# A change to a kernel

A Trainium2 kernel in Tile. Each change is traced through the code before it is run; then its result is given, and at the end why.

## The inputs

From the reference program:

~~~python
D_MODEL = 1024
BATCH = 1
SEQ = 1024
DEPTH = 1
HEAD_DIM = 64
SSM_WIDTH = 3 * D_MODEL // 8
FFT_WIDTH = D_MODEL // 4
ATT_WIDTH = D_MODEL - SSM_WIDTH - FFT_WIDTH
SSM_GROUP = 16
SSM_GROUPS = SSM_WIDTH // SSM_GROUP
SSM_STATE = 64
FFT_HEADS = FFT_WIDTH // HEAD_DIM
N_Q_HEADS = ATT_WIDTH // HEAD_DIM
N_KV_HEADS = 2
GQA_GROUP = N_Q_HEADS // N_KV_HEADS
KV_WIDTH = N_KV_HEADS * HEAD_DIM
IN_WIDTH = SSM_WIDTH + FFT_WIDTH + ATT_WIDTH + 2 * KV_WIDTH
WINDOW = 128
BLOCK = 128
KV_SPAN = 3 * BLOCK
D_FF = ((8 * D_MODEL // 3 + 255) // 256) * 256
DT_MIN = 1e-3
DT_MAX = 1e-1
RMS_EPS = 1e-6
NEG_INF = -1e30
N_BRANCHES = 4
BRANCH_WIDTH = D_MODEL // N_BRANCHES
LRU_CONV = 4
LRU_BLOCKS = 8
LRU_BLOCK = BRANCH_WIDTH // LRU_BLOCKS
LRU_C = 8.0
POOL_WINDOWS = (2, 4, 8, 16)
POOL_GROUP = BRANCH_WIDTH // len(POOL_WINDOWS)
HGRN_HEADS = 4
HGRN_DK = BRANCH_WIDTH // HGRN_HEADS
HGRN_DV = BRANCH_WIDTH // HGRN_HEADS
HGRN_CHUNK = 64
SCONV_WIDTH = 3
D_FF_2 = 4 * D_MODEL
def setup_inputs(seed=0):
    out = dict(first_inputs(seed))
    for name, value in second_inputs(seed + 1).items():
        if name != "x":
            out[name + "_2"] = value
    return out
def setup_inputs(seed=0):
    import zlib
    import numpy as np
    out = dict(_drawn_inputs(seed))
    spreads = {}
    factors = {'lam_re': 200.0,
     'conv_b': 8.0,
     'lru_b_a_2': 64.0,
     'lru_b_x_2': 30.236,
     'hgrn_norm_2': 14.111,
     'lam_im': 64.0,
     'log_dt': 45.984,
     'b_re': 45.0,
     'b_im': 46.184,
     'c_re': 44.528,
     'c_im': 43.184,
     'lru_conv_b_2': 4.29,
     'pool_scale_2': 3.91}
    for name, (base, spread) in spreads.items():
        noise = np.random.default_rng([zlib.crc32(name.encode()), seed]).standard_normal(out[name].shape)
        drawn = base * np.exp(spread * noise) if base else spread * noise
        out[name] = jnp.asarray(drawn.astype(out[name].dtype))
    for name, factor in factors.items():
        out[name] = (out[name] * factor).astype(out[name].dtype)
    return out
~~~

## The kernel

This version passes the check below. Parts that the changes do not touch are left out, as marked.

~~~python
import math
from contextlib import ExitStack
import numpy as np
import concourse.bacc as bacc
import concourse.bass as bass
import concourse.tile as tile
from concourse import mybir
from concourse.bass_utils import run_bass_kernel_spmd
F32 = mybir.dt.float32
F32R = mybir.dt.float32r
I32 = mybir.dt.int32
BF16 = mybir.dt.bfloat16
AF = mybir.ActivationFunctionType
ALU = mybir.AluOpType
PSUM = bass.MemoryType.PSUM
DRAM = bass.MemoryType.DRAM
P = 128
T = 1024
H = 512
KT = 8
EPS = 1e-6
NG = 24
MAGIC = 12582912.0
# ... lines 24 to 31 left out
PC = {}
# ... lines 33 to 42 left out
NPC = _n
class K:
    pass
def drive(*streams):
    live = [[g, float(n), 0.0, None] for g, n in streams]
    while live:
# ... lines 49 to 51 left out
        try:
            c = next(s[0])
        except StopIteration:
            live.remove(s)
            continue
        if callable(c):
            s[3] = c
        else:
            s[2] += c
def finish(gen):
    drive((gen, 1.0))
class Tagged:
    def __init__(self, pool, bufs):
        self.pool, self.bufs = pool, bufs
    def tile(self, shape, dt, tag, name):
        return self.pool.tile(shape, dt, tag=tag, bufs=self.bufs[tag], name=name)
class Cut:
    def __init__(self, t):
        self.t, self.n = t, 0
    def tile(self, shape, dt, tag=None, name=None):
        o, self.n = self.n, self.n + shape[1]
        t = self.t[:, o:o + shape[1]]
        return t if dt == F32 else t.bitcast(dt)
    def next(self, n):
        return lambda: self.tile([P, n], F32)
def rr(ap):
    return ap.bitcast(F32)
class Weights:
    AHEAD = 1
    def __init__(self, k, src, n, first=0):
        self.k, self.src, self.n = k, src, n
        self.loaded = self.pos = first
        self.parts = {}
    def _prep(self, i, room=None):
        nc, pool = self.k.nc, self.k.wp
        r = pool.tile([P, KT, P], F32, tag="raw", bufs=2, name=f"wraw{i}")
        nc.sync.dma_start(out=r, in_=self.src[i])
        if room:
            hi, lo = (room(F32R).rearrange("p (m c) -> p m c", c=P) for _ in range(2))
        else:
            hi = pool.tile([P, KT, P], F32R, tag="whi", bufs=3, name=f"whi{i}")
            lo = pool.tile([P, KT, P], F32R, tag="wlo", bufs=3, name=f"wlo{i}")
        nc.scalar.copy(hi, r)
        nc.vector.tensor_tensor(out=lo, in0=r, in1=rr(hi), op=ALU.subtract)
        self.parts[i] = (hi, lo)
    def next(self, n=1, room=None):
        while self.loaded < min(self.pos + n + self.AHEAD, self.n):
            self._prep(self.loaded, room if self.pos + 2 <= self.loaded < self.pos + n else None)
            self.loaded += 1
        out = [self.parts.pop(self.pos + j) for j in range(n)]
        self.pos += n
        return out if n > 1 else out[0]
def mm3(nc, ps, rhs, halves, first=True, last=True):
    cut = lambda h: h if isinstance(h, slice) else S2H[h]
    n = len(rhs)
    for i, (wh, wl, xh, xl) in enumerate(rhs):
        a, z = first and i == 0, last and i == n - 1
        for h in halves:
            nc.tensor.matmul(ps(h), lhsT=wh, rhs=xh[:, cut(h)], start=a, stop=False)
        for h in halves:
            nc.tensor.matmul(ps(h), lhsT=wh, rhs=xl[:, cut(h)], start=False, stop=False)
        for h in halves:
            nc.tensor.matmul(ps(h), lhsT=wl, rhs=xh[:, cut(h)], start=False, stop=z)
def lin(k, ps, wsub, act, halves=(0, 1)):
    hi, lo = wsub
    mm3(k.nc, ps,
        [(hi[:, i], lo[:, i], act[0][i], act[1][i]) for i in range(KT)], halves)
def new_act(k):
    hi = [k.ap.tile([P, T], F32R, tag=f"ah{i}", name=f"acth{i}") for i in range(KT)]
    lo = [k.ap.tile([P, T], F32R, tag=f"al{i}", name=f"actl{i}") for i in range(KT)]
    return hi, lo
def split(k, hi, lo, x):
    k.nc.scalar.copy(hi, x)
    k.nc.vector.tensor_tensor(out=lo, in0=x, in1=rr(hi), op=ALU.subtract)
def rsqrt(V, r, ms, t):
    M, Ad = ALU.mult, ALU.add
    V.tensor_scalar(out=r.bitcast(I32), in0=ms.bitcast(I32), scalar1=-0.5, scalar2=float(0x5F3759DF), op0=M, op1=Ad)
    for _ in range(3):
        newton(V, r, ms, t)
def newton(V, r, ms, t):
    M, Ad = ALU.mult, ALU.add
    V.scalar_tensor_tensor(out=t, in0=r, scalar=-0.5, in1=r, op0=M, op1=M)
    V.tensor_tensor(out=t, in0=t, in1=ms, op=M)
    V.scalar_tensor_tensor(out=r, in0=t, scalar=1.5, in1=r, op0=Ad, op1=M)
def row_rstd(k, srcs):
    nc, V = k.nc, k.nc.vector
    n = len(srcs)
    st = k.sm.tile([P, 4, 2], F32, tag="st", bufs=4, name="st")
    ss, ms, r, t = (st[:, j, 0:n] for j in range(4))
    for j, s in enumerate(srcs):
        nc.scalar.activation(k.bd["junk"](), s, AF.Square, accum_out=ss[:, j:j + 1])
    nc.scalar.activation(t, ss, AF.Sqrt, scale=1.0 / T, bias=k.eps)
    V.tensor_scalar(out=ms, in0=ss, scalar1=1.0 / T, scalar2=EPS, op0=ALU.mult, op1=ALU.add)
    V.reciprocal(out=r, in_=t)
    newton(V, r, ms, t)
    return r
def post_pair(k, ys, xs, gg, dst):
    nc, V = k.nc, k.nc.vector
    r = row_rstd(k, ys)
    for j, y in enumerate(ys):
        V.scalar_tensor_tensor(out=y, in0=y, scalar=r[:, j:j + 1], in1=gg, op0=ALU.mult, op1=ALU.mult)
        V.tensor_tensor(out=y, in0=y, in1=xs[j], op=ALU.add)
        nc.sync.dma_start(out=dst[j], in_=y)
def scaled_T(k, ys, ps_of):
    nc = k.nc
    r = row_rstd(k, ys)
    dg = []
    for j in range(2):
        dg.append(k.bd["dg"]())
        nc.scalar.mul(dg[j], k.ident, r[:, j:j + 1])
    for q in range(2):
        ps = ps_of()
        for i in range(4):
            kt = 4 * q + i
            for j in range(2):
                nc.tensor.matmul(ps[:, i, j * P:(j + 1) * P], lhsT=ys[j][:, kt * P:(kt + 1) * P], rhs=dg[j], start=True, stop=True)
        for i in range(4):
            yield 4 * q + i, ps[:, i]
def pre_pair(k, ys, pr, A, sh, act):
    nc, V = k.nc, k.nc.vector
    o = slice(pr * 256, pr * 256 + 256)
    for kt, ps in scaled_T(k, ys, lambda: k.pmm.tile([P, 4, 256], F32, tag="pmm", name="ps_tr")):
        hi, lo = act[0][kt][:, o], act[1][kt][:, o]
        a = A[:, kt:kt + 1]
        if sh is None:
            nc.scalar.activation(hi, ps, AF.Copy, scale=a)
            V.scalar_tensor_tensor(out=lo, in0=ps, scalar=a, in1=rr(hi), op0=ALU.mult, op1=ALU.subtract)
        else:
            u = k.bd["u"]()
            nc.scalar.activation(u, ps, AF.Identity, scale=a, bias=sh[:, kt:kt + 1])
            split(k, hi, lo, u)
class Boundary:
    def __init__(self, k, src, dst, gg, A, sh, act):
        self.k, self.src, self.dst, self.gg_row, self.A, self.sh, self.act = k, src, dst, gg, A, sh, act
        self.xs = {}
    def load(self, tt):
        if tt < 8:
            self.xs[tt] = self.k.bd["xl"]()
            self.k.nc.sync.dma_start(out=self.xs[tt], in_=self.src[tt])
    def start(self):
        self.gg = self.k.bd["gg"]()
        self.k.nc.sync.dma_start(out=self.gg, in_=self.gg_row)
        self.load(0)
        self.load(1)
    def row(self, Y, tt):
# ... lines 197 to 199 left out
        elif tt % 2:
            t = (tt - 1, tt)
        else:
            return
        ys = [Y[i] for i in t]
        post_pair(k, ys, [self.xs[i] for i in t], self.gg, [self.dst[i] for i in t])
        for i in t:
            self.load(i + 2)
        if self.act is not None:
            pre_pair(k, ys, tt // 2, self.A, self.sh, self.act)
def rows(k, parts, lhs, tt, ps, start=True, stop=True):
    nc = k.nc
    o = slice(tt * P, (tt + 1) * P)
    n = len(parts)
    for i in range(n):
        a, z = start and i == 0, stop and i == n - 1
        wh, wl = (a_.rearrange("p m c -> p (m c)") for a_ in parts[i])
        xh, xl = (a_[:, o] for a_ in lhs[i])
        for c in range(2):
            nc.tensor.matmul(ps[c], lhsT=xh, rhs=wh[:, S2H[c]], start=a, stop=False)
        for c in range(2):
            nc.tensor.matmul(ps[c], lhsT=xh, rhs=wl[:, S2H[c]], start=False, stop=False)
        for c in range(2):
            nc.tensor.matmul(ps[c], lhsT=xl, rhs=wh[:, S2H[c]], start=False, stop=z)
def rows_sum(k, ps, y, first):
    for c in range(2):
        o = y[:, S2H[c]]
        if first:
            k.nc.scalar.copy(o, ps[c])
        else:
            k.nc.vector.tensor_tensor(out=o, in0=o, in1=ps[c], op=ALU.add)
def row_halves(k):
    return [k.psm.tile([P, H], F32, tag="psm", name="ps_row") for _ in range(2)]
def row_pair(k):
    p = k.pmm.tile([P, T], F32, tag="pmm", name="ps_rows")
    return [p[:, S2H[c]] for c in range(2)]
def rows_group(k, w, lhs, Y, first, bnd=None, n_early=0):
    n = len(lhs)
    parts = w.next(n, k.bd["spare"] if n > 2 else None)
    if bnd is not None:
        bnd.start()
    early = {}
    for tt in range(n_early):
        early[tt] = (row_halves if tt < 2 else row_pair)(k)
        rows(k, parts[:2], lhs[:2], tt, early[tt], stop=False)
    for tt in range(8):
        if tt in early:
            ps = early[tt]
            rows(k, parts[2:], lhs[2:], tt, ps, start=False)
        else:
            ps = row_halves(k)
            rows(k, parts, lhs, tt, ps)
        rows_sum(k, ps, Y[tt], first)
        if bnd is not None:
            bnd.row(Y, tt)
def halves(k, w, act, n=2):
    ws = w.next(n)
    ps = [[k.psm.tile([P, H], F32, tag="psm", name="ps_half") for _ in range(2)] for _ in range(n)]
    for o, h in ((slice(0, 512), 0), (slice(512, 768), 1), (slice(768, 1024), 1)):
        for t in range(n):
            lin(k, lambda _: ps[t][h][:, o.start - h * H:o.stop - h * H], ws[t], act, (o,))
    return ps
def ffn(k, w, n_groups, up, bnd):
    Y = [k.t4.tile([P, T], F32, tag="y4", bufs=KT, name=f"y{m}") for m in range(8)]
    pend = None
    for G in range(n_groups):
        g = [tuple(k.t4.tile([P, T], F32R, tag="g4", bufs=8, name=n) for n in ("ghi", "glo")) for _ in range(2)]
        up(G, g)
        if pend is not None and G < n_groups - 1:
            rows_group(k, w, pend, Y, G == 1)
            pend = None
        pend = (pend or []) + g
    rows_group(k, w, pend, Y, False, bnd, 3)
def ffn1(k, w, act, bnd):
# ... lines 274 to 288 left out
    def up(G, g):
        for j in range(2):
            f = 2 * G + j
            cg, cv = (k.t4.tile([P, T], F32, tag="c4", bufs=4, name=n) for n in ("cg", "cv"))
            if f == 0:
                pg, pv = halves(k, w, act)
            else:
                pg, pv = ([k.pmm.tile([P, T], F32, tag="pmm", name=n)] for n in ("ps_g", "ps_v"))
# ... lines 297 to 304 left out
def ffn2(k, w, act, bnd):
    nc, V = k.nc, k.nc.vector
    def up(G, g):
        first = halves(k, w, act) if G == 0 else None
        for j in range(2):
            r = k.t4.tile([P, T], F32, tag="c4", bufs=4, name="rl")
            if G == 0:
                ps = first[j]
            else:
                ps = [k.pmm.tile([P, T], F32, tag="pmm", name="ps_u")]
# ... lines 315 to 321 left out
def gemv1(k, i, r):
    nc = k.nc
    nc.sync.dma_start(out=r, in_=k.A["wa"][i])
    nc.vector.tensor_tensor_reduce(out=r, in0=r, in1=k.crow, scale=1.0, scalar=0.0, op0=ALU.mult, op1=ALU.add,
                                   accum_out=k.mod[:, i:i + 1])
def mod_rest(k, room):
    V = k.nc.vector
    for i in range(16, 48):
        gemv1(k, i, room(i))
        yield 1.0
    V.tensor_tensor(out=k.mod[:, 16:48], in0=k.mod[:, 16:48], in1=k.pcall("b_ada")[:, 16:48], op=ALU.add)
    V.tensor_tensor(out=k.cols[:, 8:16], in0=modcol(k, 2), in1=k.pcall("g_post_mix"), op=ALU.mult)
    V.scalar_tensor_tensor(out=k.cols[:, 16:24], in0=modcol(k, 4), scalar=1.0, in1=k.pcall("g_pre_ffn"), op0=ALU.add, op1=ALU.mult)
    V.tensor_tensor(out=k.cols[:, 24:32], in0=modcol(k, 5), in1=k.pcall("g_post_ffn"), op=ALU.mult)
    for j, o in ((0, 8), (1, 24)):
        k.nc.sync.dma_start(out=k.rows[j:j + 1].rearrange("a (m p) -> p (a m)", p=P), in_=k.cols[:, o:o + 8])
def modcol(k, i):
    return k.mod[:, 8 * i:8 * i + 8]
def small_exp(k, pool, x, shape, tag, minus_one=False):
    nc, V = k.nc, k.nc.vector
    mk = lambda n: pool.tile(shape, F32, tag=f"{tag}_{n}", name=f"{tag}_{n}")
    n, f, p, e = mk("n"), mk("f"), mk("p"), mk("e")
    ei = pool.tile(shape, I32, tag=f"{tag}_i", name=f"{tag}_i")
# ... lines 345 to 367 left out
NS = 48
def s5_tables(k, sp, tmp):
    nc, V = k.nc, k.nc.vector
    s = sp.tile([P, 3, NS], F32, name="s5s")
    nc.sync.dma_start(out=s, in_=k.A["s5s"].rearrange("p a g d -> p a (g d)"))
    lr, li, ld = s[:, 0], s[:, 1], s[:, 2]
    mk = lambda n, shape=(P, NS): sp.tile(list(shape), F32, name="s5_" + n)
# ... lines 375 to 381 left out
    def reduce(o, n):
        V.tensor_scalar(out=n, in0=o, scalar1=INV2PI, scalar2=MAGIC, op0=M, op1=Ad)
        V.tensor_scalar(out=n, in0=n, scalar1=MAGIC, scalar2=None, op0=Su)
        for c in (C2PI_1, C2PI_2, C2PI_3):
            V.scalar_tensor_tensor(out=o, in0=n, scalar=-c, in1=o, op0=M, op1=Ad)
        V.tensor_scalar(out=o, in0=o, scalar1=3.1415925, scalar2=-3.1415925, op0=ALU.min, op1=ALU.max)
# ... lines 388 to 402 left out
    are, aim = mk("are"), mk("aim")
# ... lines 404 to 408 left out
    u0, u1 = (tmp.tile([P, 8, NS], F32, tag="t2", name=f"s5_u{j}") for j in (0, 1))
    def cmul(ore, oim, a, b, t0, t1):
        tt(t0, a[0], b[0], M)
        tt(t1, a[1], b[1], M)
        tt(ore, t0, t1, Su)
        tt(t0, a[0], b[1], M)
        tt(t1, a[1], b[0], M)
        tt(oim, t0, t1, Ad)
# ... lines 417 to 439 left out
    q = [sp.tile([P, NS, 8], F32, name=f"s5_q{c}") for c in (0, 1)]
# ... lines 441 to 451 left out
    e = [sp.tile([P, NS, 8], F32, name=f"s5_e{c}") for c in (0, 1)]
# ... lines 453 to 455 left out
        pr, pi = (v(pw[:, c], d)[:, :, es] for c in (0, 1))
# ... lines 457 to 460 left out
    return dict(q=q, e=e, r8=r8, w8=w8)
def s5(k, sp, tb, U):
    nc, V = k.nc, k.nc.vector
    M, Ad, Su = ALU.mult, ALU.add, ALU.subtract
    t2 = lambda n: k.t2.tile([P, 512], F32, tag="t2", name="s5" + n)
    ps_ = lambda n, shape=(P, 512): k.ps5.tile(list(shape), F32, tag="psm", name="ps_" + n)
    zs = sp.tile([P, 352], F32, name="c_z")
    nc.sync.dma_start(out=zs, in_=k.A["c_z"])
    jm = sp.tile([P, P], F32, name="c_j")
    nc.sync.dma_start(out=jm, in_=k.A["c_j"])
    kio = sp.tile([P, P], F32, name="c_k")
    nc.sync.dma_start(out=kio, in_=k.A["c_k"])
    def inputs(s, c):
        c.kt = sp.tile([P, 2, 8, 16], F32, tag="kt", bufs=1, name="kt")
        c.cts, c.wvs = [], []
        dd = sp.tile([16, 8, 16], F32, tag="dd", bufs=1, name="dd")
        V.tensor_tensor(out=dd, in0=k.ident[0:16, 0:16].unsqueeze(1).to_broadcast([16, 8, 16]),
                        in1=k.pcall("dskip")[0:16, 8 * s:8 * s + 8].unsqueeze(2).to_broadcast([16, 8, 16]), op=M)
        for b in range(4):
            g0 = 8 * s + 2 * b
            bb = sp.tile([P, 2, 4, 16], F32, tag="bb", bufs=2, name="bb")
            nc.sync.dma_start(out=bb, in_=k.A["s5b"][g0 // 2])
            ct = sp.tile([P, 3, 2, 16], F32, tag="ct", bufs=5, name="ct")
# ... lines 484 to 504 left out
    def within(c):
        c.tm = k.tm([P, 8, 8, 16])
        for hf in range(2):
            tp = ps_("t", (P, 4, P))
            for ii in range(4):
                i = 4 * hf + ii
                for d, off in ((0, 112 + 16 * (7 - i)), (1, 112 - 16 * i)):
                    nc.tensor.matmul(tp[:, ii], lhsT=zs[:, off:off + P], rhs=c.kt[:, d].rearrange("p g c -> p (g c)"),
                                     start=d == 0, stop=d == 1)
            for ii in range(4):
                nc.scalar.copy(c.tm[:, :, 4 * hf + ii], tp[:, ii].rearrange("p (g c) -> p g c", c=16))
            yield 1.0
    def begin(s, c, b, q):
# ... lines 518 to 522 left out
        L3 = sp.tile([P, 4, 192], F32, tag="l3", bufs=2, name="l3")
# ... lines 524 to 548 left out
    def scan(q):
        q.y = t2("y")
        x, y = q.x, q.y
        V.tensor_tensor(out=x, in0=q.cs, in1=q.vp, op=M)
        V.tensor_tensor(out=y, in0=q.sn, in1=q.jp, op=M)
        V.tensor_tensor(out=x, in0=x, in1=y, op=Su)
        for n in range(4):
            o = slice(n * P, (n + 1) * P)
            rv = tb["r8"][:, q.n0 + n:q.n0 + n + 1].to_broadcast([P, P])
            ya, xa = (y[:, o], x[:, o]) if n % 2 == 0 else (y[:, o][:, ::-1], x[:, o][:, ::-1])
            V.tensor_tensor_scan(out=ya, data0=rv, data1=xa, initial=0.0, op0=M, op1=Ad)
        yield 1.0
# ... lines 561 to 594 left out
def fourier(k, fp, y):
    nc, V = k.nc, k.nc.vector
    M, Ad, Su = ALU.mult, ALU.add, ALU.subtract
    ps_ = lambda n, shape=(P, 512): k.pat.tile(list(shape), F32, tag="sc", name="ps_" + n)
# ... lines 599 to 611 left out
    ps = ps_("cw", (P, 2, 2, P))
# ... lines 613 to 630 left out
    AB = [k.scr(0, c).rearrange("p (t e) -> p t e", t=4) for c in range(2)]
# ... lines 632 to 651 left out
        mp = ps_("m", (P, 1))
        for tt in range(4):
            nc.tensor.matmul(mp, lhsT=AB[0][:, tt, t * P:(t + 1) * P], rhs=k.altc, start=tt == 0, stop=False)
        nc.tensor.matmul(mp, lhsT=a5[:, t * P:(t + 1) * P], rhs=alt[:, 0:1], start=False, stop=True)
# ... lines 656 to 661 left out
def attention(k, sp, q, kt, vt):
# ... lines 663 to 667 left out
    nsink = sp.tile([P, 6], F32, name="nsink")
    V.tensor_scalar(out=nsink, in0=sink, scalar1=-1.0, scalar2=None, op0=ALU.mult)
    room = [(5, 0), (5, 1), (6, 0), (6, 1), (0, 0), (0, 1)]
    def begin(n, c):
        c.k0, c.k1 = max(n - 1, 0), min(n + 2, 8)
        c.n, c.nk = n, (c.k1 - c.k0) * P
        sm = sp.tile([P, 4, 6], F32, tag="asm", bufs=3, name="asm")
        c.nm, c.es, c.den, c.rd = (sm[:, j] for j in range(4))
        c.ss = [k.scr(*room[3 * (n % 2) + t])[:, 0:768].rearrange("p (w s) -> p w s", w=2) for t in range(3)]
    def score(c, h):
        t, w = divmod(h, 2)
        n, nk, s = c.n, c.nk, c.ss[t]
        b0 = (c.k0 - n + 1) * P
        o = slice(64 * w, 64 * w + 64)
        ps = k.psm.tile([P, 384], F32, tag="psm", name="ps_s")
        nc.tensor.matmul(ps[:, :nk], lhsT=q[t][o, n * P:(n + 1) * P], rhs=kt[o, c.k0 * P:c.k1 * P], start=True, stop=True)
        V.tensor_tensor_reduce(out=s[:, w, :nk], in0=ps[:, :nk], in1=bias[t][:, w, b0:b0 + nk], scale=1.0,
                               scalar=nsink[:, h:h + 1], op0=ALU.add, op1=ALU.min, accum_out=c.nm[:, h:h + 1])
    def exp(c, h):
        s = c.ss[h // 2][:, h % 2, :c.nk]
        nc.scalar.activation(s, s, AF.Exp, scale=-1.0, bias=c.nm[:, h:h + 1], accum_out=c.den[:, h:h + 1])
        if h == 5:
            V.tensor_tensor(out=c.es, in0=sink, in1=c.nm, op=ALU.add)
            nc.scalar.activation(c.es, c.es, AF.Exp)
    def turn(c, h):
        t, w = divmod(h, 2)
        tp = k.pat.tile([P, 384], F32, tag="sc", name="ps_pt")
        pt = sp.tile([P, 384], F32, tag="pt", bufs=2, name="pt")
        for b in range(c.k1 - c.k0):
            nc.tensor.transpose(tp[:, b * P:(b + 1) * P], c.ss[t][:, w, b * P:(b + 1) * P], k.ident)
        nc.scalar.copy(pt[:, :c.nk], tp[:, :c.nk])
        return pt
    def weigh(c, h, pt):
        nb = c.k1 - c.k0
        w = h % 2
        for b in range(nb):
            nc.tensor.matmul(c.op[:, h], lhsT=pt[:, b * P:(b + 1) * P], rhs=vt[:, c.k0 + b, 64 * w:64 * w + 64], start=b == 0, stop=b == nb - 1)
    def end(c):
        n = c.n
        V.tensor_tensor(out=c.den, in0=c.den, in1=c.es, op=ALU.add)
        V.reciprocal(out=c.rd, in_=c.den)
        os = sp.tile([P, 384], F32, tag="os", bufs=1, name="os")
        V.tensor_tensor(out=os.rearrange("p (h v) -> p h v", h=6), in0=c.op, in1=c.rd.unsqueeze(2).to_broadcast([P, 6, 64]), op=ALU.mult)
        tp = k.pat.tile([P, 3, P], F32, tag="sc", name="ps_ot")
        for t in range(3):
            nc.tensor.transpose(tp[:, t], os[:, t * P:(t + 1) * P], k.ident)
        for t in range(3):
            nc.scalar.copy(q[t][:, n * P:(n + 1) * P], tp[:, t])
# ... lines 716 to 721 left out
    for n in range(8):
# ... lines 723 to 727 left out
        c.op = k.pat.tile([P, 6, 64], F32, tag="o", name="ps_o")
# ... lines 729 to 743 left out
def to_chunks(k, uj, u):
    d = k.dp.tile([8, P, P], F32, tag="uj", bufs=3, name="uj_d")
    k.nc.sync.dma_start(out=d.rearrange("j p k -> p j k"), in_=uj)
    k.nc.sync.dma_start(out=u.rearrange("p g k -> p (g k)"), in_=d.rearrange("j (c g) k -> (j c) (g k)", c=16))
def s5_out(k, U, y):
    nc, V = k.nc, k.nc.vector
    wg = [k.t2.tile([P, 3, P], F32, tag="t2", name="wglu") for _ in range(3)]
    for i in range(3):
        nc.sync.dma_start(out=wg[i], in_=k.A["wglu"][:, i])
    for s in range(3):
        d = k.dp.tile([8, P, P], F32, tag=f"uy{s}", name=f"uy{s}")
        nc.sync.dma_start(out=d.rearrange("j (c g) k -> (j c) (g k)", c=16), in_=U[s].rearrange("p g k -> p (g k)"))
        nc.sync.dma_start(out=U[s], in_=d.rearrange("j p k -> p j k"))
    for m in range(3):
        hi, lo = y(m)
        for h in range(2):
            j = slice(4 * h, 4 * h + 4)
            ps = k.psm.tile([P, 4, P], F32, tag="psm", name="ps_glu")
            for i in range(3):
                nc.tensor.matmul(ps, lhsT=wg[i][:, m], rhs=U[i][:, j], start=i == 0, stop=i == 2)
            sg, o = (k.t2.tile([P, 4, P], F32, tag="t2", name=n) for n in ("sg", "so"))
# ... lines 765 to 768 left out
def start(k, w, act, xp, room):
    nc, V = k.nc, k.nc.vector
    k.bd = dict(junk=lambda: xp.tile([P, T], BF16, name="junk"))
    xs = []
    for tt in range(8):
        x = xp.tile([P, T], F32, name=f"x{tt}")
        nc.sync.dma_start(out=x, in_=k.A["x"][tt])
        xs.append(x)
    nc.sync.dma_start(out=k.crow, in_=k.A["cb"])
    ws = w.next(2)
    for pr in range(4):
        r = row_rstd(k, xs[2 * pr:2 * pr + 2])
        for j in range(2):
            x = xs[2 * pr + j]
            V.tensor_scalar(out=x, in0=x, scalar1=r[:, j:j + 1], scalar2=None, op0=ALU.mult)
    ps = [k.pmm.tile([P, T], F32, tag="pmm", name="ps_z") for _ in range(2)]
    A = k.cols[:, 0:8]
    for kt in range(KT):
        for i in (kt, 8 + kt):
            gemv1(k, i, room())
            V.tensor_tensor(out=k.mod[:, i:i + 1], in0=k.mod[:, i:i + 1], in1=k.pc("b_ada", i), op=ALU.add)
        V.scalar_tensor_tensor(out=A[:, kt:kt + 1], in0=k.mod[:, 8 + kt:9 + kt], scalar=1.0, in1=k.pc("g_pre_mix", kt),
                               op0=ALU.add, op1=ALU.mult)
        for h in range(2):
            pt = k.psm.tile([P, 4, P], F32, tag="psm", name="ps_x")
            for j in range(4):
                nc.tensor.transpose(pt[:, j], xs[4 * h + j][:, kt * P:(kt + 1) * P], k.ident)
            u = xp.tile([P, H], F32, tag="u", bufs=4, name="u")
            nc.scalar.activation(u, pt.rearrange("p a b -> p (a b)"), AF.Identity, scale=A[:, kt:kt + 1], bias=k.mod[:, kt:kt + 1])
            split(k, act[0][kt][:, S2H[h]], act[1][kt][:, S2H[h]], u)
        for t in range(2):
            mm3(nc, lambda h: ps[t][:, S2H[h]], [(ws[t][0][:, kt], ws[t][1][:, kt], act[0][kt], act[1][kt])], (0, 1),
                first=kt == 0, last=kt == KT - 1)
    return ps
def block1_mixer(k, w, boundary):
    nc, tc = k.nc, k.tc
    def tp(n, c, bufs=1, **kw):
        return c.enter_context(tc.tile_pool(name=n, bufs=bufs, reuse_waits="tile", **kw))
    with ExitStack() as c0:
        k.psm = k.ps5 = tp("psm", c0, 4, space=PSUM)
        c_mm, c_left, c_u = ExitStack(), ExitStack(), ExitStack()
        k.pmm = tp("pmm", c_mm, 2, space=PSUM)
        act = new_act(k)
        spa = tp("s5a", c_left)
        k.crow = spa.tile([P, T], F32, name="crow")
        c_wa = ExitStack()
        wa = tp("wa", c_wa)
        room = lambda: wa.tile([P, T], F32, tag="wa", bufs=4, name="wa")
        with ExitStack() as c1:
            first = start(k, w, act, tp("stx", c1), room)
        k.t4 = Tagged(tp("t4", c0, side="right"), dict(t4=8))
        up = tp("s5u", c_u, side="right")
        k.t2 = tp("t2", c_u, 14, side="right")
        U = [up.tile([P, KT, P], F32, name=f"U{s}") for s in range(3)]
        z = []
        def w_in(i):
            if i < 2:
                ps = first[i]
            else:
                ps = k.pmm.tile([P, T], F32, tag="pmm", name="ps_z")
                lin(k, lambda h: ps[:, S2H[h]], w.next(), act)
            t = k.t4.tile([P, T], F32, tag="t4", name=f"z{i}")
            if i < 3:
# ... lines 832 to 834 left out
            elif 5 <= i < 8:
                nc.scalar.mul(t, ps, -0.125)
            else:
                nc.scalar.copy(t, ps)
            z.append(t)
        for i in range(3):
            w_in(i)
        k.tm = lambda s: spa.tile(s, F32, tag="tm", bufs=1, name="tm")
# ... lines 843 to 846 left out
        def y(i):
            if i not in names:
                names[i] = tuple(k.ap.tile([P, T], F32R, tag=t % i, name="act") for t in ("ah%d", "al%d"))
            return names[i]
        def main():
# ... lines 852 to 854 left out
            vt = k.t4.tile([P, KT, P], F32, tag="t4", name="vt")
            for hf in range(2):
                ps = k.pmm.tile([P, 4, P], F32, tag="pmm", name="ps_vt")
                for b in range(4):
                    nc.tensor.transpose(ps[:, b], z[9][:, (4 * hf + b) * P:(4 * hf + b + 1) * P], k.ident)
                nc.scalar.copy(vt[:, 4 * hf:4 * hf + 4], ps)
            c_mm.close()
            k.pat = Tagged(tp("pat", c_mm, space=PSUM), dict(sc=3, o=1))
            k.scr = lambda i, j: k.ap.tile([P, T], F32, tag=("ah%d", "al%d")[j] % i, name="scr")
            yield from fourier(k, z[3:5], y)
            ready.append(1)
            yield from attention(k, sp, z[5:8], z[8], vt)
            c_mm.close()
            k.pmm = tp("pmm_b", c_mm, 2, space=PSUM)
            for t in range(2):
                split(k, *y(5 + t), z[5 + t])
            Y.extend(k.t4.tile([P, T], F32, tag="t4", name=f"y{tt}") for tt in range(8))
            for n in range(2):
                parts, lhs = w.next(2), [y(i) for i in W_OUT_ORDER[2 * n:2 * n + 2]]
                for tt in range(8):
                    ps = row_pair(k)
# ... lines 876 to 878 left out
        def rest():
            yield lambda: ready
            yield from mod_rest(k, lambda i: k.scr(*((7, 0), (7, 1), (1, 1), (1, 0))[i % 2]))
        Y, ready = [], []
        drive((main(), 200.0), (s5(k, sp, tb, U), 160.0), (rest(), 50.0))
        c_left.close()
        out = tp("s5y", c0)
        for i in (7, 0, 1, 2):
            names[i] = tuple(out.tile([P, T], F32R, name=f"s5y{i}{n}") for n in "hl")
        split(k, *y(7), z[7])
        s5_out(k, U, y)
        c_u.close()
        rows_group(k, w, [y(i) for i in W_OUT_ORDER[4:]], Y, False, boundary(tp("bnd", c0)))
        c_mm.close()
def block_diag(k, j):
    t = k.mp.tile([P, 2, P], F32, tag="bd", bufs=2, name=f"bd{j}")
    k.nc.sync.dma_start(out=t, in_=k.A["bd"][:, j])
    return t
def short_conv(k, z):
# ... lines 898 to 900 left out
    for i in range(2):
        t = k.t4.tile([P, T], F32, tag="bt", name="sc_c")
# ... lines 903 to 908 left out
    for i in range(2):
        y = k.t4.tile([P, T], F32, tag="ys", name="sc_y")
# ... lines 911 to 917 left out
def pooling(k, z):
# ... lines 919 to 921 left out
    pinv = k.mp.tile([P, 2, 16], F32, name="pinv")
    nc.sync.dma_start(out=pinv, in_=k.A["c_pinv"])
    out, ds = [], []
    def last():
        for x, d, i in zip(out, ds, (0, 1)):
            for h in (0, 1):
                ps = k.psm.tile([P, H], F32, tag="psm", name="ps_pl")
                nc.tensor.matmul(ps, lhsT=wb[:, i], rhs=d[:, S2H[h]], start=True, stop=True)
                nc.scalar.activation(x[:, S2H[h]], ps, AF.Copy, scale=k.pc("psc", i))
    for i in range(2):
        x = k.t4.tile([P, T], F32, tag="ys", name="pl_x")
        nc.scalar.copy(x, z())
        bufs = [k.t4.tile([P, T], F32, tag="bt", name="pl_s") for _ in range(2)]
# ... lines 935 to 949 left out
def lru_tables(k):
    nc, V = k.nc, k.nc.vector
    M, Ad = ALU.mult, ALU.add
    mp = Cut(k.mp.tile([P, 20], F32, name="lt"))
    mk = lambda n: mp.tile([P, 2], F32)
# ... lines 955 to 971 left out
def lru(k, z, sp4):
# ... lines 973 to 976 left out
    for i in range(2):
        ps = z()
        xc = k.t4.tile([P, T], F32, tag="ys", name="lru_xc")
        nc.scalar.activation(xc, ps, AF.Identity, scale=k.pc("lcw3", i), bias=k.pc("lcb", i))
# ... lines 981 to 984 left out
    for i in range(2):
        t = k.t4.tile([P, T], F32, tag="ys", name="lru_gl")
# ... lines 987 to 989 left out
    for i in range(2):
        xc, g = out[i], []
        for w, b in ((wa, "lba"), (wx, "lbx")):
            t = k.t4.tile([P, T], F32, tag="bt", name="lru_g")
            for h in (0, 1):
                pg = k.psm.tile([P, H], F32, tag="psm", name="ps_lru")
# ... lines 996 to 1001 left out
        w = k.t4.tile([P, T], F32, tag="bt", name="lru_w")
# ... lines 1003 to 1013 left out
def hgrn_bounds(k):
    nc, V = k.nc, k.nc.vector
    mp = Cut(k.mp.tile([P, 10], F32, name="hb"))
    mk = lambda n: mp.tile([P, 2], F32)
# ... lines 1018 to 1028 left out
def hgrn_qk(k, z, first):
# ... lines 1030 to 1032 left out
    mk = lambda n, tag="m4": k.t4.tile([P, T], F32, tag=tag, name="h_" + n)
# ... lines 1034 to 1053 left out
def hgrn_vg(k, z, vt, g):
    nc, V = k.nc, k.nc.vector
    mk = lambda n, tag: k.t4.tile([P, T], F32, tag=tag, name="h_" + n)
    for i in range(2):
        t, v = mk("i", "bt"), k.t4.tile([P, KT, P], F32, tag="m4", name="h_vt")
        nc.scalar.copy(t, z())
        for hf in range(2):
            ps = k.psm.tile([P, 4, P], F32, tag="psm", name="ps_hv")
# ... lines 1062 to 1067 left out
        ps = z()
# ... lines 1069 to 1073 left out
def hgrn(k, q, kk, b, vt, g):
    nc, V = k.nc, k.nc.vector
    M, Ad, Su = ALU.mult, ALU.add, ALU.subtract
    mask = k.mp.tile([P, 7, 64], F32, name="hmask")
    nc.sync.dma_start(out=mask, in_=k.A["c_mask"])
    mi = mask.bitcast(I32)
    t2 = lambda n: k.t2.tile([P, H], F32, tag="t2", name="h" + n)
    sb = [k.mp.tile([P, 2, 64], F32, name=f"hst{j}") for j in range(2)]
# ... lines 1082 to 1084 left out
    qb = [k.t2.tile([P, 4, 2, 64], F32, tag="qb", name="h_qb") for _ in range(2)]
# ... lines 1086 to 1088 left out
    for i in range(2):
        for hf in range(2):
            o = S2H[hf]
            qs, ks, bs = q[i][:, o], kk[i][:, o], b[i][:, o]
            ST = k.t2.tile([P, 2, 4, P], F32, tag="st4", name="h_st")
            for e in range(2):
                r = slice(64 * e, 64 * e + 64)
                ps = k.psm.tile([P, 4, P], F32, tag="psm", name="ps_hd")
# ... lines 1097 to 1101 left out
            for l in range(7):
                w = 64 >> l
                E = t2("E")
# ... lines 1105 to 1117 left out
                ps = k.psm.tile([P, 4, 2, 64], F32, tag="psm", name="ps_hl")
# ... lines 1119 to 1129 left out
            dk = k.mp.tile([P, 4], F32, tag="hdk", bufs=2, name="hdk")
# ... lines 1131 to 1134 left out
            ps = k.psm.tile([P, 4, P], F32, tag="psm", name="ps_hk")
# ... lines 1136 to 1142 left out
            po = k.psm.tile([P, 4, 2, 64], F32, tag="psm", name="ps_ho")
            for c in range(4):
# ... lines 1145 to 1150 left out
                if n < 7:
                    pst = k.psm.tile([P, 2, 64], F32, tag="psm", name="ps_hs")
# ... lines 1153 to 1164 left out
            sm = k.mp.tile([P, 3, 8], F32, tag="hsm", bufs=2, name="hsm")
# ... lines 1166 to 1173 left out
            ps = k.psm.tile([P, 4, P], F32, tag="psm", name="ps_ht")
# ... lines 1175 to 1178 left out
def mixer2(k, w, act, boundary):
    nc, V, tc = k.nc, k.nc.vector, k.tc
    c0 = ExitStack()
    tp = lambda n, c=c0, bufs=1, **kw: c.enter_context(tc.tile_pool(name=n, bufs=bufs, reuse_waits="tile", **kw))
    k.pmm = tp("pmm2", bufs=2, space=PSUM)
    k.psm = tp("psm2", bufs=4, space=PSUM)
    k.t4 = Tagged(tp("m2t4"), dict(m4=8, ys=6, bt=3, sg=4))
    k.mp = tp("m2s")
    def z():
        ps = k.pmm.tile([P, T], F32, tag="pmm", name="ps_z2")
        lin(k, lambda h: ps[:, S2H[h]], w.next(), act)
        return ps
    def gate():
        sg = k.t4.tile([P, T], F32, tag="sg", name="sgate")
        nc.scalar.activation(sg, z(), AF.Sigmoid)
        return sg
    def gates():
        out = []
        for _ in range(4):
            out.append(gate())
            yield 10.4
        return out
    def parts(tag, x):
        hi, lo = (k.t4.tile([P, T], F32R, tag=tag, name=n) for n in ("phi", "plo"))
        split(k, hi, lo, x)
        return hi, lo
    ys, merged = {}, [None] * KT
    def weigh(br, q, sgs, y):
        wh, wl = w.next()
        for j in range(4):
            m, sg = 4 * q + j, sgs[j]
            if merged[m] is None:
                merged[m] = dst = k.t4.tile([P, T], F32, tag="m4", name=f"merged{m}")
            else:
                dst = sg
            for h in (0, 1):
                ps = k.psm.tile([P, H], F32, tag="psm", name="ps_bo")
# ... lines 1216 to 1220 left out
    with ExitStack() as ch:
        k.t2 = Tagged(tp("m2h", ch), dict(t2=5, st4=1, qb=2))
        qkb = hgrn_qk(k, z, first)
        vt, ys[2] = [], []
        sp4 = lru_tables(k)
        got = {}
        def main():
            yield from hgrn_vg(k, z, vt, ys[2])
            ys[3] = yield from short_conv(k, z)
            ys[1], last = yield from pooling(k, z)
            sgs = []
            for j in range(4):
                sgs.append(gate())
                yield 10.4
                if j == 1:
                    last()
            got["sgs"] = sgs
        drive((main(), 167.0), (hgrn(k, *qkb, vt, ys[2]), 50.0))
    k.by = tp("m2y")
    def branch(br, sgs=None):
        y = []
        for i in range(2):
            hi, lo = (k.by.tile([P, T], F32R, tag="by", bufs=4, name=n) for n in ("byh", "byl"))
            split(k, hi, lo, ys[br][i])
            y.append((hi, lo))
        for q in range(2):
            if sgs is None:
                sgs = yield from gates()
            weigh(br, q, sgs, y)
            yield 10.4
            sgs = None
    def lru_():
        ys[0] = yield from lru(k, z, sp4)
    finish(branch(3, got["sgs"]))
    l = lru_()
    for _ in range(4):
        next(l)
    drive((branch(1), 104.0), (l, 2.0))
    finish(branch(0))
    c = branch(2)
    for _ in range(5):
        next(c)
    lhs = [parts("bt" if m == 3 else "ys", merged[m]) for m in range(4)]
    finish(c)
    for m in range(4, KT):
        if m < 6:
            hi, lo = (k.by.tile([P, T], F32R, tag="by", bufs=4, name=n) for n in ("phi", "plo"))
            split(k, hi, lo, merged[m])
            lhs.append((hi, lo))
        else:
            lhs.append(parts("sg", merged[m]))
    Y = [k.t4.tile([P, T], F32, tag="m4", name=f"y{tt}") for tt in range(8)]
    tile_ = lambda tag, n, dt=F32: k.t4.tile([P, T], dt, tag=tag, name=n)
    k.bd = dict(junk=lambda: k.mp.tile([P, T], BF16, name="junk"), dg=Cut(tile_("bt", "dg")).next(P), xl=lambda: tile_("ys", "xl"), gg=lambda: tile_("bt", "gg"),
                spare=lambda dt: tile_("ys", "spare", dt))
    rows_group(k, w, lhs[0:2], Y, True)
    rows_group(k, w, lhs[2:4], Y, False)
    rows_group(k, w, lhs[4:], Y, False, boundary())
    c0.close()
def ffn_order(n_groups, ups, down):
    out = []
    for G in range(n_groups):
        for f in (2 * G, 2 * G + 1):
            out += [("col",) + u(f) for u in ups]
        if G:
            out += [("row", down, 2 * G - 2), ("row", down, 2 * G - 1)]
    return out + [("row", down, 2 * n_groups - 2), ("row", down, 2 * n_groups - 1)]
BRANCHES = [3, 1, 0, 2]
W_OUT_ORDER = [3, 4, 5, 6, 7, 0, 1, 2]
# ... lines 1290 to 1293 left out
    slots = {0: [4, 3, 5, 6, 8, 9, 7, 2], 1: [0, 1]}
# ... lines 1295 to 1302 left out
N_SUB = len(weight_order())
def pack_weights(d):
    out = np.empty((N_SUB, P, KT, P), np.float32)
    for n, (kind, a, b) in enumerate(weight_order()):
        if kind == "col":
            out[n] = d[a][:, b * P:(b + 1) * P].reshape(KT, P, P).transpose(1, 0, 2)
        elif kind == "row":
            out[n] = d[a][b * P:(b + 1) * P].reshape(P, KT, P)
        else:
            w = d["w_branch_2"][a][:, b * H:(b + 1) * H]
            out[n] = w.reshape(2, P, 4, P).transpose(1, 2, 0, 3).reshape(P, KT, P)
    return out
def cols(v):
    v = np.asarray(v, np.float32).reshape(-1)
    return v.reshape(-1, P).T
Q_HEADS = [0, 3, 1, 4, 2, 5]
U_COLS = np.arange(384).reshape(3, 8, 16).transpose(0, 2, 1).reshape(-1)
def pack(i):
# ... lines 1321 to 1335 left out
    def put(name, v):
        o, n = PC[name]
        pc[:, o:o + n] = v
# ... lines 1339 to 1350 left out
    put("hnorm", np.tile(f["hgrn_norm_2"][0], 2)[:, None])
    put("sink", np.broadcast_to(f["sink"][0][Q_HEADS], (P, 6)))
    put("dskip", np.tile(f["d_skip"][0].reshape(NG, 16).T, (8, 1)))
    a["pcol"] = pc
    def dup(v):
        return np.tile(v[0].transpose(2, 1, 0), (2, 1, 1))
# ... lines 1357 to 1361 left out
    cr, ci = (np.tile(f[n][0].transpose(2, 0, 1), (2, 1, 1)) for n in ("c_re", "c_im"))
    a["s5c"] = np.stack([cr, ci], 1).reshape(P, 2, 12, 2, 16).transpose(2, 0, 1, 3, 4)
    a["wglu"] = f["w_glu"][0][U_COLS][:, U_COLS].reshape(3, P, 3, P).transpose(1, 0, 2, 3)
    def blocks(v, n):
        m = P // n
        out = np.zeros((P, v.shape[0] // m, P), np.float32)
        for j in range(v.shape[0]):
            o = (j % m) * n
            out[o:o + n, j // m, o:o + n] = v[j]
        return out
    a["bd"] = np.stack([blocks(f["w_fft"][0], 64), blocks(f["pool_w_2"][0], 64),
                        blocks(f["lru_w_a_2"][0], 32), blocks(f["lru_w_x_2"][0], 32)], 1)
    a.update(constants())
# ... lines 1375 to 1416 left out
def setup(ctx, tc, A):
# ... lines 1418 to 1420 left out
    tp = lambda n, **kw: ctx.enter_context(tc.tile_pool(name=n, bufs=1, **kw))
    cp, k.sm = tp("const"), tp("small")
    k.wp, k.ap, k.dp = tp("wp"), tp("actp"), tp("dram", space=DRAM)
    pcol = cp.tile([P, NPC], F32, name="pcol")
    nc.sync.dma_start(out=pcol, in_=A["pcol"])
    k.pcall = lambda n: pcol[:, PC[n][0]:PC[n][0] + PC[n][1]]
    k.pc = lambda n, i: pcol[:, PC[n][0] + i:PC[n][0] + i + 1]
    k.ident = cp.tile([P, P], F32, name="ident")
    nc.sync.dma_start(out=k.ident, in_=A["c_id"])
    ccol = cp.tile([P, 4], F32, name="ccol")
    nc.sync.dma_start(out=ccol, in_=A["c_col"])
    k.sgn, k.altc, k.pwin = ccol[:, 0:1], ccol[:, 1:2], ccol[:, 2:4]
    k.hpi = cp.tile([P, 1], F32, name="hpi")
    nc.vector.memset(k.hpi, math.pi / 2)
    k.eps = cp.tile([P, 1], F32, name="eps")
    nc.vector.memset(k.eps, EPS)
    k.one = cp.tile([P, 1], F32, name="one")
    nc.vector.memset(k.one, 1.0)
    k.mod = cp.tile([P, 48], F32, name="mod")
    k.cols = cp.tile([P, 32], F32, name="cols")
    return k
def ffn_phase(k, fn, w, act, boundary):
    with ExitStack() as c:
        tp = lambda n, bufs=1, **kw: c.enter_context(k.tc.tile_pool(name=n, bufs=bufs, reuse_waits="tile", **kw))
        k.pmm = tp("pmmf", bufs=2, space=PSUM)
        k.psm = tp("psmf", bufs=4, space=PSUM)
        k.t4 = tp("f4")
        bp = tp("fb")
        k.bd = bound_tiles(bp)
        k.bd["spare"] = lambda dt: k.t4.tile([P, T], dt, tag="c4", bufs=4, name="spare")
        fn(k, w, act, boundary)
def bound_tiles(p, xl=3):
    return dict(junk=lambda: p.tile([P, T], BF16, name="junk"),
                dg=lambda: p.tile([P, P], F32, tag="dg", bufs=4, name="dg"),
                xl=lambda: p.tile([P, T], F32, tag="xl", bufs=xl, name="xl"),
                gg=lambda: p.tile([P, T], F32, name="gg"),
                u=lambda: p.tile([P, 256], F32, tag="u", bufs=2, name="u"),
                spare=lambda dt: p.tile([P, T], dt, tag="spare", bufs=4, name="spare"))
class Later:
    def __init__(self, k, *a, last=False):
        self.k, self.a, self.last, self.act = k, a, last, None
    def start(self):
        self.act = None if self.last else new_act(self.k)
        self.b = Boundary(self.k, *self.a, self.act)
        self.b.start()
    def row(self, Y, tt):
        self.b.row(Y, tt)
def build(tc, A, out):
    with ExitStack() as ctx:
        k = setup(ctx, tc, A)
        w = Weights(k, A["W"], N_SUB)
        x = [A["x"]] + [k.dp.tile([8, P, T], F32, name=f"xr{j}") for j in range(3)] + [out]
        k.rows = k.dp.tile([2, T], F32, name="rows")
        row = lambda j: k.rows[j:j + 1].to_broadcast([P, T])
        b = [Later(k, x[0], x[1], row(0), k.cols[:, 16:24], modcol(k, 3)),
             Later(k, x[1], x[2], row(1), k.pcall("n_mix_pre"), None),
             Later(k, x[2], x[3], A["gr"][0], k.pcall("n_mlp_pre"), None),
             Later(k, x[3], x[4], A["gr"][1], None, None, last=True)]
        def first(pool):
            k.bd = bound_tiles(pool, 2)
            return b[0]
        block1_mixer(k, w, first)
        ffn_phase(k, ffn1, w, b[0].act, b[1])
        mixer2(k, w, b[1].act, lambda: b[2])
        ffn_phase(k, ffn2, w, b[2].act, b[3])
def kernel(**inputs):
    arrays = pack(inputs)
    nc = bacc.Bacc("TRN2", target_bir_lowering=False, num_devices=1)
    A = {n: nc.dram_tensor("in_" + n, a.shape, F32, kind="ExternalInput").ap() for n, a in arrays.items()}
    out = nc.dram_tensor("out", (8, P, T), F32, kind="ExternalOutput").ap()
    with tile.TileContext(nc) as tc:
        build(tc, A, out)
    r = run_bass_kernel_spmd(nc, [{"in_" + n: a for n, a in arrays.items()}], core_ids=[0])
    return np.ascontiguousarray(r.results[0]["out"].reshape(1, T, KT * P))
~~~

## The check

Each version is built for the chip and then run in the instruction-level simulator with its race detector on. The run must end, and the outputs must be finite and agree with the reference within bounds. A version can fail by a data race, a semaphore race, a deadlock, NaN or inf, wrong values, a read of memory that it has not written, or a refusal by the build. The simulator fills memory that was never written with NaN and refuses most reads of bytes that still belong to an earlier tile. Tile gives a tile its slot at its first write; tiles of one tag take their slots in the order in which the code first writes them, while other ready work may be reordered; a deadlock over slots is found when the kernel is built.

## Change 1, to the kernel above

~~~diff
--- before.py
+++ after.py
@@ -152,25 +152,34 @@
         V.scalar_tensor_tensor(out=y, in0=y, scalar=r[:, j:j + 1], in1=gg, op0=ALU.mult, op1=ALU.mult)
         V.tensor_tensor(out=y, in0=y, in1=xs[j], op=ALU.add)
         nc.sync.dma_start(out=dst[j], in_=y)
-def scaled_T(k, ys, ps_of):
+def scaled_T(k, ys, pr, ps_of):
     nc = k.nc
     r = row_rstd(k, ys)
-    dg = []
+    late = pr >= k.bd["late"]
+    sc = []
     for j in range(2):
-        dg.append(k.bd["dg"]())
-        nc.scalar.mul(dg[j], k.ident, r[:, j:j + 1])
+        if late:
+            sc.append(k.bd["dg"]())
+            nc.scalar.mul(sc[j], k.ident, r[:, j:j + 1])
+        else:
+            sc.append(k.bd["z"]())
+            nc.scalar.mul(sc[j], ys[j], r[:, j:j + 1])
     for q in range(2):
         ps = ps_of()
         for i in range(4):
             kt = 4 * q + i
             for j in range(2):
-                nc.tensor.matmul(ps[:, i, j * P:(j + 1) * P], lhsT=ys[j][:, kt * P:(kt + 1) * P], rhs=dg[j], start=True, stop=True)
+                o = ps[:, i, j * P:(j + 1) * P]
+                if late:
+                    nc.tensor.matmul(o, lhsT=ys[j][:, kt * P:(kt + 1) * P], rhs=sc[j], start=True, stop=True)
+                else:
+                    nc.tensor.transpose(o, sc[j][:, kt * P:(kt + 1) * P], k.ident)
         for i in range(4):
             yield 4 * q + i, ps[:, i]
 def pre_pair(k, ys, pr, A, sh, act):
     nc, V = k.nc, k.nc.vector
     o = slice(pr * 256, pr * 256 + 256)
-    for kt, ps in scaled_T(k, ys, lambda: k.pmm.tile([P, 4, 256], F32, tag="pmm", name="ps_tr")):
+    for kt, ps in scaled_T(k, ys, pr, lambda: k.pmm.tile([P, 4, 256], F32, tag="pmm", name="ps_tr")):
         hi, lo = act[0][kt][:, o], act[1][kt][:, o]
         a = A[:, kt:kt + 1]
         if sh is None:
@@ -1271,7 +1280,7 @@
             lhs.append(parts("sg", merged[m]))
     Y = [k.t4.tile([P, T], F32, tag="m4", name=f"y{tt}") for tt in range(8)]
     tile_ = lambda tag, n, dt=F32: k.t4.tile([P, T], dt, tag=tag, name=n)
-    k.bd = dict(junk=lambda: k.mp.tile([P, T], BF16, name="junk"), dg=Cut(tile_("bt", "dg")).next(P), xl=lambda: tile_("ys", "xl"), gg=lambda: tile_("bt", "gg"),
+    k.bd = dict(junk=lambda: k.mp.tile([P, T], BF16, name="junk"), late=4, z=lambda: tile_("bt", "z"), dg=Cut(tile_("bt", "dg")).next(P), xl=lambda: tile_("ys", "xl"), gg=lambda: tile_("bt", "gg"),
                 spare=lambda dt: tile_("ys", "spare", dt))
     rows_group(k, w, lhs[0:2], Y, True)
     rows_group(k, w, lhs[2:4], Y, False)
@@ -1449,8 +1458,9 @@
         k.bd = bound_tiles(bp)
         k.bd["spare"] = lambda dt: k.t4.tile([P, T], dt, tag="c4", bufs=4, name="spare")
         fn(k, w, act, boundary)
-def bound_tiles(p, xl=3):
+def bound_tiles(p, xl=3, z=2, late=4):
     return dict(junk=lambda: p.tile([P, T], BF16, name="junk"),
+                late=late, z=lambda: p.tile([P, T], F32, tag="z", bufs=z, name="z"),
                 dg=lambda: p.tile([P, P], F32, tag="dg", bufs=4, name="dg"),
                 xl=lambda: p.tile([P, T], F32, tag="xl", bufs=xl, name="xl"),
                 gg=lambda: p.tile([P, T], F32, name="gg"),
@@ -1477,7 +1487,7 @@
              Later(k, x[2], x[3], A["gr"][0], k.pcall("n_mlp_pre"), None),
              Later(k, x[3], x[4], A["gr"][1], None, None, last=True)]
         def first(pool):
-            k.bd = bound_tiles(pool, 2)
+            k.bd = bound_tiles(pool, 2, 1, 4)
             return b[0]
         block1_mixer(k, w, first)
         ffn_phase(k, ffn1, w, b[0].act, b[1])
~~~

### Trace

1. Hunks in diff order.
 - `scaled_T`: gains `pr`. `late = pr >= k.bd["late"]` picks the old diagonal path (`dg`, [P,128]) or a new path that fills `k.bd["z"]()` (a [P,1024] F32 tile) by `nc.scalar.mul` and transposes it with `k.ident` into the `pmm` tile.
 - `pre_pair`: passes `pr`.
 - `mixer2`: `k.bd` gains `late=4` and `z` on tag `bt` (3 slots). `dg` is still a `Cut` over a `bt` tile.
 - `bound_tiles`: gains `z=2, late=4`, and a tag `z` of 4 KiB slots.
 - `first` in `build`: `bound_tiles(pool, 2, 1, 4)`, so `xl` has 2 slots, `z` has 1, and `late` is 4.

2. Which path runs? `pre_pair(k, ys, tt // 2, ...)` is called at odd `tt`, so `pr` is 0, 1, 2, 3. All three dictionaries hold `late=4`, and `3 >= 4` is false. The new path is taken by every pair and `dg` is never written.

3. Does the new path compute the same numbers? Old: out[m,n] = sum over k of ys[k,m]·diag(r)[k,n] = ys[n,m]·r[n]. New: row n of `ys` times r[n], then transposed. These are equal. The write range `ps[:, i, j*P:(j+1)*P]` is unchanged.

4. Are the operands legal? `nc.scalar.mul` reads SBUF F32 with a [P,1] scale and writes SBUF F32. The transpose takes a [128,128] F32 input and the F32 `k.ident` and writes F32 to PSUM, the same form as `pt[:, j]` in `start`. Each output region is 512 bytes inside a 2 KiB bank. Nothing accumulates there, so a cleared `has_written` bit costs nothing.

5. Space in the FFN phases, per partition: `wp` 8+12+12 = 32 KiB. `actp` 16×4 = 64 KiB. `f4` 32+32+16 = 80 KiB. `fb`: junk 2, `xl` 12, `gg` 4, `u` 2, `z` 8 = 28 KiB. The sum is 204 KiB = 208896 bytes; the old `fb`, with `dg` 2 KiB and no `z`, was 22 KiB, giving 198 KiB. The Trainium skill's SBUF page gives about 208 KiB usable, which leaves about 4096 bytes for `const` and `small`. The visible part: ident 512, mod 192, cols 128, ccol 16, three small columns, `st` 4×32 = 128, so about 1 KiB. `pcol` is NPC×4 and NPC is left out, as are any tiles in `ffn1`. The total cannot be closed, and no overflow is shown.

6. Space in block 1 at `bnd`: `wp` 32, `actp` 64, `t4` 32, `s5y` 8×4 = 32. `bnd`: junk 2, `xl` 8, `gg` 4, `u` 2, `spare` 16, `z` 4 = 36. The sum is 196 KiB plus constants. The visible tiles fit.

7. `mixer2` slots on `bt` (3). `parts("bt" ...)` for m = 3 takes two and the second `rows_group` reads them last. The `dg` tile is never written, so it takes no slot. `gg` takes one slot at `start` and is read until the last `post_pair`. Pair 0 writes z0 and z1 into the other two. Pair 1's z0 needs pair 0's z0 back, whose last reader is transpose (q=1, i=3, j=0), and nothing before that reader needs pair 1. Three slots suffice. Tag order phi, plo, gg, z0, z1, z0', z1' matches code order.

8. FFN slots: tag `z` has 2 slots and two tiles are live per pair, so the same reasoning holds. For the last boundary `act` is None and `pre_pair` is not called.

9. Block 1 has one `z` slot. Trip pr = 0:
 - j=0: `sc.append(k.bd["z"]())`, then `nc.scalar.mul(sc[0], ys[0], ...)`. The only slot goes to A = sc[0].
 - j=1: another tile B = sc[1] of the same tag. Its first write must wait until A is released.
 - A's readers are the transposes with j=0, eight of them: i = 0..3 for q=0 and for q=1. A is released after all eight.
 - Code order on TensorE is (q0,i0,j0) reads A, (q0,i0,j1) reads B, (q0,i1,j0) reads A, and so on.
 In code order (q0,i0,j1) waits for B's write, B's write waits for A's release, and A's release waits for (q0,i1,j0) and six more that stand behind (q0,i0,j1). That is a cycle.

10. Can the scheduler escape by hoisting all eight j=0 transposes ahead of the j=1 ones? They are ready as far as data goes. `pmm_b` has two slots, so the ps tiles of q=0 and q=1 could both be live. The question is whether TensorE writes within one tile may swap. `ps` is [P,4,256] F32 = 4 KiB = two banks; i=0 and i=1 share the first, i=2 and i=3 the second. (q0,i0,j1) and (q0,i1,j0) therefore write one bank on the same 128 partitions. Tile tracks PSUM dependencies by bank and leaves two TensorE writes of one bank in queue order. The kernel relies on that order: `halves` opens the group for columns 512:768 and then the group for 768:1024 in one bank, each with `start=True`. The Trainium skill's PSUM page says such a start clears the written bits of the whole bank, so swapping those groups would lose partial sums. With that order kept, (q0,i1,j0) may not pass (q0,i0,j1), and hoisting is closed off.

11. The cycle is then: B's first write → release of A → (q0,i1,j0) → (q0,i0,j1), same bank → B's write. Extra `pmm` slots do not break it, because both transposes are inside one tile. If same-bank transposes to disjoint columns were free to swap, the hoist would go through with two `pmm` slots. That is the one doubt left.

12. Remaining places. `y` is read by the mul, by the store to `dst` and by the statistics, all tracked reads. `u` is needed in block 1 (`sh` is `modcol(k, 3)`) and `bound_tiles` still provides it. `spare` and `xl` are unchanged. No access is left unordered by the change.

13. Weighing: arithmetic, operands and the two other `z` allotments hold. The FFN space total is close but unproven. The block 1 boundary asks for two simultaneously live `z` tiles from one slot, with interleaved readers in shared banks. That is met at the first pair on any schedule that keeps same-bank order, and it should appear when slots are assigned at build. The forecast is a deadlock.

Verdict before the run: it deadlocks (chance of passing: 19 in 100).

### Result

The version deadlocked.

~~~text
DeadlockException: Deadlock detected!
Tile z_3639 (needed by I-3640, InstActivation from kernel.py::166) is waiting for a slot of tag 'z' (without tag= or offset=, a tile's tag is its name) of pool 'bnd' (bufs=1); all of that tag's slots are held by z_3637.
Tile whi21_4330 (needed by I-4332, InstTensorCopy from kernel.py::94) is waiting for a slot of tag 'whi' of pool 'wp' (bufs=3); all of that tag's slots are held by whi18_3523, whi19_4146, whi20_4152.
Tile wraw23_4454 (needed by I-4455, InstDMACopy from kernel.py::88) is waiting for a slot of tag 'raw' of pool 'wp' (bufs=2); all of that tag's slots are held by wraw21_4328, wraw22_4382.
If the tiles on a line above must be live at the same time, raise bufs= for their tag or give some of them another tag.
  line 1501, in kernel: with tile.TileContext(nc) as tc:
~~~

## Trying a fix

Step 9 found this: `z_3639` is its second tile B, held out of pool `bnd` (bufs=1) by `z_3637`, its A. The `whi` and `raw` lines are likely queued behind it. A repair must supply two `z` slots at block 1's boundary.

~~~diff
--- before.py
+++ after.py
@@ -1488,5 +1488,5 @@
              Later(k, x[3], x[4], A["gr"][1], None, None, last=True)]
         def first(pool):
-            k.bd = bound_tiles(pool, 2, 1, 4)
+            k.bd = bound_tiles(pool, 2, 2, 4)
             return b[0]
         block1_mixer(k, w, first)
~~~

With two slots both tiles of a pair are live together, and the next pair waits only for transposes already ahead of it. Pool `bnd` grows by 4 KiB, which brings step 6's 196 KiB to 200 KiB before constants, below the 204 KiB of the FFN phases. The remaining risk is an SBUF overflow there, if left-out constants exceed about 4 KiB. Chance of passing: 84 in 100.

The patched version passed the check.

The run confirms that two `z` slots end the deadlock and that 4 KiB more in `bnd` fits; it was not run on a chip. The patch cures the fault and gives up only the single-slot allotment. "A repair must supply two `z` slots" is too strong: `late` at 0 in `first` would use `dg` instead. The forecast's "204 KiB of the FFN phases" is 202 KiB in the visible tiles of the first FFN phase and 194 KiB in those of the second, so about 6 KiB, not 4, were left for what is not counted.

## Why change 1 failed

The rule comes from the message's own advice: tiles of one tag that must be live at the same time need as many slots. Before the change the two live tiles of a pair were `dg` tiles, with `bufs=4` in block 1. Readers that alternate between the two tiles in TensorE's queue were therefore harmless there.

On a chip. The build stops while the instructions are being ordered, so no program exists and nothing reaches a chip.

The trace in hindsight. Steps 9 to 11 decided it. Step 10 is false where it says "swapping those groups would lose partial sums": `start=True` clears written bits, not data, so whole groups may swap, and only interleaving them loses sums. Its bar on hoisting was partly inferred; the build confirms that no hoist rescued the slot, though not why. The patched version shows that two `z` slots suffice in block 1 and in the first FFN phase, that three `bt` slots suffice in `mixer2`, and that the space fits. Step 5 left the space open over left-out NPC and `ffn1` lines. It also counts 2 KiB for `u` in `fb`, which is false: `pre_pair` asks for `u` only when `sh` is not None, and no boundary run in an FFN phase has that. The sum of its visible tiles in the first FFN phase is 202 KiB, not 204, which leaves about 6,000 bytes, not about 4096; before the change it was 196 KiB, not 198. The second FFN phase never calls `pre_pair`, so it asks for neither `dg` nor `z`, and its sum is 194 KiB before and after the change.

To carry over. Whenever a tile gets a new tag or a tag gets fewer `bufs`, count how many tiles of that tag the code writes before the first one's last reader. If they outnumber the slots, check whether any reader of the first has to wait, through data or through its engine's order, for a later one to be written; alternating TensorE readers that write one bank of one PSUM tile are one such case.
